# A change to a kernel

A Trainium2 kernel in Tile. Each change is traced through the code before it is run; then its result is given, and at the end why.

## The inputs

From the reference program:

~~~python
D_MODEL = 1024
BATCH = 1
SEQ = 512
DEPTH = 2
RW_HEADS = 8
RW_HEAD = 64
RW_DIM = RW_HEADS * RW_HEAD
RW_LORA_W = 64
RW_LORA_A = 64
RW_LORA_G = 128
RW_SPLITS = [RW_DIM, 2 * RW_DIM, 3 * RW_DIM, 3 * RW_DIM + RW_LORA_W,
             3 * RW_DIM + RW_LORA_W + RW_LORA_A]
SG_GROUPS = 4
SG_CHUNK = 128
SG_GROUP_DIM = 128
SG_DIM = SG_GROUPS * SG_GROUP_DIM
AB_SHIFT_DIM = 3 * RW_DIM + RW_LORA_W + RW_LORA_A + RW_LORA_G
AB_IN_DIM = AB_SHIFT_DIM + 2 * SG_DIM
AB_MIX_DIM = RW_DIM + SG_DIM
MLA_HEADS = 16
MLA_Q_RANK = 256
MLA_KV_RANK = 256
MLA_NOPE = 64
MLA_ROPE = 32
MLA_V = 64
MLA_QK = MLA_NOPE + MLA_ROPE
MLA_IN_DIM = MLA_Q_RANK + MLA_KV_RANK + MLA_ROPE
MLA_MIX_DIM = MLA_HEADS * MLA_V
ROPE_THETA = 10000.0
Q_BLOCK = 128
MEM_LEN = 256
XA_HEADS = 4
XA_HEAD = D_MODEL // XA_HEADS
MOE_GROUPS = 4
MOE_PER_GROUP = 8
MOE_EXPERTS = MOE_GROUPS * MOE_PER_GROUP
MOE_TOPK = 2
MOE_FF = 512
MOE_BLOCK = 128
DN_ALPHA = (2 * DEPTH) ** 0.25
LN_EPS = 1e-5
RMS_EPS = 1e-6
~~~

The reference program's inputs, by name, type and shape:

~~~text
x: float32 [1, 512, 1024]
mem: float32 [1, 256, 1024]
ab_w_in: float32 [1, 1024, 2816]
ab_mu: float32 [1, 1792]
rw_w0: float32 [1, 512]
rw_w2: float32 [1, 64, 512]
rw_a0: float32 [1, 512]
rw_a2: float32 [1, 64, 512]
rw_g2: float32 [1, 128, 512]
rw_k_k: float32 [1, 512]
rw_k_a: float32 [1, 512]
rw_r_k: float32 [1, 8, 64]
rw_gn_g: float32 [1, 512]
rw_gn_b: float32 [1, 512]
sg_ln_g: float32 [1, 4, 128]
sg_ln_b: float32 [1, 4, 128]
sg_ws: float32 [1, 4, 128, 128]
sg_b: float32 [1, 4, 128]
ab_w_out: float32 [1, 1024, 1024]
mla_w_in: float32 [1, 1024, 544]
mla_q_norm: float32 [1, 256]
mla_kv_norm: float32 [1, 256]
mla_wq_b: float32 [1, 256, 1536]
mla_wkv_b: float32 [1, 256, 2048]
mla_w_out: float32 [1, 1024, 1024]
ln1_g: float32 [2, 1024]
ln1_b: float32 [2, 1024]
xa_wq: float32 [2, 1024, 1024]
xa_wkv: float32 [2, 1024, 2048]
xa_wo: float32 [2, 1024, 1024]
ln2_g: float32 [2, 1024]
ln2_b: float32 [2, 1024]
moe_w_group: float32 [2, 1024, 4]
moe_b_group: float32 [2, 4]
moe_w_expert: float32 [2, 1024, 32]
moe_b_expert: float32 [2, 32]
moe_w_gate: float32 [2, 32, 1024, 512]
moe_w_up: float32 [2, 32, 1024, 512]
moe_w_down: float32 [2, 32, 512, 1024]
ln3_g: float32 [2, 1024]
ln3_b: float32 [2, 1024]
~~~

## The kernel

This version passes the check below. Parts that the changes do not touch are left out, as marked.

~~~python
import math
from contextlib import ExitStack, contextmanager
from itertools import islice
import numpy as np
import concourse.bass as bass
import concourse.tile as tile
from concourse import mybir
from concourse.bass import IndirectOffsetOnAxis
F32 = mybir.dt.float32
F32R = mybir.dt.float32r
BF16 = mybir.dt.bfloat16
I32 = mybir.dt.int32
# ... lines 13 to 16 left out
DRAM = bass.MemoryType.DRAM
P = 128
T = 512
NT = T // P
D = 1024
KD = D // P
NE = 32
FF = 512
# ... lines 25 to 32 stand in the diff
    def __init__(self, nc, tc, A, out):
        self.nc, self.tc, self.A, self.out = nc, tc, A, out
        self.rings, self.nsplit = [], 4
        self.lo_eng = nc.vector
        self.keys, self.vals = {}, {}
        self.kept = None
    @contextmanager
    def psums(self, name, **tags):
        with self.tc.tile_pool(name="ps_" + name, bufs=1, space=PSUM, reuse_waits="tile") as ps:
            self.ps, self.pst = ps, tags
            yield
    def keep_psums(self, name, **tags):
        self.kept = ExitStack()
        self.kept.enter_context(self.psums(name, **tags))
    def psum(self, tag, name="ps"):
        return self.ps.tile([P, 512], F32, name=name, tag=tag, bufs=self.pst[tag])
    def pool(self, st, name, side="right"):
        with self.tc.high_priority():
            return st.enter_context(self.tc.tile_pool(name=name, bufs=1, side=side, reuse_waits="tile"))
    def ring(self, st, name, n, at=0):
# ... lines 53 to 57 left out
    def wtile(self, name="wc", dt=F32):
        p, tag, n = r = self.rings.pop(0)
        if n:
            self.rings.append(r)
        return p.tile([P, 2048], dt, name=name, tag=tag, bufs=n or 1)
# ... lines 63 to 66 left out
    def low(self):
        if isinstance(self.lo_eng, list):
            self.lo_eng.append(self.lo_eng.pop(0))
            return self.lo_eng[-1]
        return self.lo_eng
    def wchunk(self, src, shape, name="wc"):
        t = self.wtile(name)
# ... lines 74 to 81 left out
    def gain(self, pool, n, l, tiles=(None, None)):
        return [self.bcast(pool, self.A[f"{n}_{x}"][l], D, f"ln{x}", t=t) for x, t in zip("gb", tiles)]
# ... lines 84 to 89 left out
    def rsqrt(self, *args, **kw):
        return run(self.rsqrt_steps(*args, **kw))
    def rsqrt_steps(self, pool, v, n, eps, name, scale=1.0, op1=ALU.add):
        V = self.nc.vector
# ... lines 94 to 96 left out
        V.tensor_scalar(x, v, scale, eps, op0=ALU.mult, op1=op1)
        yield
        yi = y.bitcast(I32)
        V.tensor_scalar(yi, x.bitcast(I32), 1, None, op0=ALU.logical_shift_right)
# ... lines 101 to 119 left out
        V = self.nc.vector
# ... lines 121 to 126 left out
    def layer_norm(self, *args, **kw):
        run(self.layer_norm_steps(*args, **kw))
    def layer_norm_steps(self, t, scale, g, b, share=256, src=None):
        V, S_, G_ = self.nc.vector, self.nc.scalar, self.nc.gpsimd
        m, r, nm = scale
        c = D - share
        w = slice(c, D)
# ... lines 134 to 136 left out
        parts = [slice(j, min(j + 512, c)) for j in range(0, c, 512)]
        for j, s in enumerate(parts):
            x = src[j][:, :s.stop - s.start] if src else t[:, s]
            V.scalar_tensor_tensor(t[:, s], x, m, g[:, s], op0=ALU.subtract, op1=ALU.mult)
# ... lines 141 to 145 left out
    def tile(self, *args, **kw):
        return self.pool.tile(*args, **kw)
def interleave(*gens):
    gens = [g if isinstance(g, tuple) else (g, 1) for g in gens]
    while gens:
        left = []
        for g, n in gens:
            try:
                for _ in range(n):
                    next(g)
# ... lines 156 to 163 left out
def split(k, hi, lo, src, eng=None):
    k.nc.scalar.copy(hi, src)
    (eng or k.low()).tensor_tensor(lo, src, hi.bitcast(F32), op=ALU.subtract)
def wsplit(k, sp, src, a, n=1024):
    if k.nsplit == 0:
        t = k.wtile("ws", F32R)
        hv, lv = (x.rearrange("p (a b) -> p a b", a=a) for x in (t[:, :n], t[:, n:2 * n]))
# ... lines 171 to 174 left out
    hv = hi[:, :n].rearrange("p (a b) -> p a b", a=a)
# ... lines 176 to 213 left out
def proj_tm(k, sp, w, c0, xh, xl, ntok, tag, consume, by_token=False, order=(0, 1), fine=False):
    nc = k.nc
    pieces, ps = [], {}
    def mm(i, c, wh, wl):
        if i not in ps:
            ps[i] = k.psum(tag, name="ptm")
        for kk in range(2):
            kc = c * 2 + kk
            s = slice(i * P, (i + 1) * P)
            (lh, ll), j = (xh[kc // 4], kc % 4) if isinstance(xh, list) else ((xh, xl), kc)
            mm3(nc, ps[i], lh[:, j, s], ll[:, j, s], wh[:, kk, :], wl[:, kk, :], kc == order[0] * 4, kc == order[1] * 4 + 3)
    for half in order:
        raw = k.wchunk(w[half * 512:(half + 1) * 512, c0:c0 + 512].rearrange("(k p) n -> p k n", p=P),
                       (4, 512), name="wt")
        for q in range(2):
            wh, wl = wsplit(k, sp, raw[:, q * 2:q * 2 + 2, :], 2)
            if by_token:
                pieces.append((half * 2 + q, wh, wl))
# ... lines 232 to 243 left out
def run(gen):
    while True:
        try:
            next(gen)
        except StopIteration as e:
            return e.value
def end_with(k, op, mem, n, stack):
    for i in range(n):
        if i == n - 4:
            k.lo_eng = k.nc.gpsimd
            next(mem)
            k.lo_eng = k.nc.vector
        if i == n - 1:
            k.lo_eng = k.nc.gpsimd
            next(mem)
            k.lo_eng = k.nc.vector
        next(op)
    run(op)
    stack.close()
    k.lo_eng = [k.nc.gpsimd, k.nc.vector]
    run(mem)
    k.lo_eng = k.nc.vector
def out_proj(k, pool, sp, w, yh, yl, gb, tags="ab", order=(0, 1), route=False, fine=False):
    nc = k.nc
    V = nc.vector
    st = [k.ln_stats(pool, i) for i in range(NT)]
    for half in range(2):
        s = slice(half * 512, (half + 1) * 512)
        def consume(i, ps):
            V.scalar_tensor_tensor(k.h[:, i, s], k.h[:, i, s], ALPHA, ps, op0=ALU.mult, op1=ALU.add)
            V.bn_stats(st[i][:, half], k.h[:, i, s])
            if half == 1:
                scale = k.ln_scale(pool, st[i], f"ln_{i}")
                if route:
                    k.router.step(i, scale, *gb)
# ... lines 279 to 281 left out
def memory_keys(k, l, pool, place, mh, ml, tag):
    nc = k.nc
    k.keys[l] = k.dram.tile([P, 4, 1024], F32, name=f"keys{l}")
    t = {}
    def store(h):
        nc.scalar.dma_start(k.keys[l][:, h], t.pop(h).bitcast(F32))
    def consume(b, ps):
        h, kk = divmod(b, 2)
        if kk == 0:
            if h:
                store(h - 1)
            t[h] = place(h)
        v = t[h].rearrange("p (j k n) -> p j k n", j=2, k=2)
        split(k, v[:, 0, kk], v[:, 1, kk], ps[:, :256], nc.vector)
        if b == KD - 1:
            store(h)
    return proj_cm(k, pool, k.A["xa_wkv"][l], 0, D, mh, ml, 256, tag, consume)
def memory_kv(k, l, place, sp, tag):
    nc, A = k.nc, k.A
    mh, ml = (place(n).rearrange("p (k n) -> p k n", k=KD) for n in ("mh", "ml"))
    load_split(k, A["memT"], mh, ml, KD, 256)
    yield
    if l not in k.keys:
        yield from memory_keys(k, l, sp, lambda h: place("keys", h), mh, ml, tag)
    k.vals[l] = k.dram.tile([P, 4, 2, 2, 256], F32, name=f"vals{l}")
    done = []
    def store():
        while done:
            h, i, v = done.pop(0)
            for j in range(2):
                nc.sync.dma_start(k.vals[l][:, h:h + 2, j, i], v[j].bitcast(F32).rearrange("p (h d) -> p h d", h=2))
    for half in range(2):
        def consume(i, ps):
            if half == 1 or i == 0:
                store()
            v = [place(n) for n in ("vh", "vl")]
            split(k, *v, ps, nc.vector)
            done.append((2 * half, i, v))
        yield from proj_tm(k, sp, A["xa_wkv"][l], D + half * 512, mh, ml, 2, tag, consume)
# ... lines 321 to 328 stand in the diff
    for b, _ in enumerate(memory_keys(k, l, None, lambda h: p.tile([P, D], F32R, name=f"kTe{h}", tag=f"last{h % 2}", bufs=1), mh, ml, tag)):
        if b == 3:
            k.lo_eng = k.nc.vector
    k.lo_eng, k.nsplit = k.nc.vector, 4
def cross_attention(k, l, rs):
    nc, tc, A, c = k.nc, k.tc, k.A, k.cst
    V = nc.vector
    M = 256
    NH, HD = 4, 256
    scale = HD ** -0.5
    with ExitStack() as st:
        if k.kept is None:
            k.keep_psums(f"xa{l}", a=4, b=4)
        st.push(k.kept)
        k.kept = None
# ... lines 344 to 346 left out
        if l not in k.vals:
            n = {"mh": 2048, "ml": 2048, "keys": 1024, "vh": 512, "vl": 512}
            run(memory_kv(k, l, lambda what, h=0: base.tile([P, n[what]], F32R, name="m" + what, bufs=1), base, "a"))
        kv = {}
        def load(h):
            kv[h] = [kvp.tile([P, 2, 2, 256], F32R, name=n, tag=n, bufs=2) for n in ("kT", "vm")]
            nc.gpsimd.dma_start(kv[h][0].rearrange("p j k n -> p (j k n)"), k.keys[l][:, h])
            nc.gpsimd.dma_start(kv[h][1], k.vals[l][:, h])
        load(0), load(1)
        with ExitStack() as s2:
# ... lines 357 to 361 left out
            gb = [base.tile([P, D], F32, name=n) for n in ("lng", "lnb")]
# ... lines 363 to 365 left out
            def consume(b, ps):
# ... lines 367 to 370 left out
                V.scalar_tensor_tensor(lo, ps, -scale, hi.bitcast(F32), op0=ALU.mult, op1=ALU.subtract)
            qgen = proj_cm(k, base, A["xa_wq"][l], 0, D, hh, hl, T, "a", consume)
            def scores(h, i2):
# ... lines 374 to 380 left out
                V.tensor_reduce(mx, ps.rearrange("p (j m) -> p j m", j=2), axis=AX.X, op=ALU.min)
# ... lines 382 to 387 left out
            def values(h):
# ... lines 389 to 399 left out
                for m in range(2):
                    t = [pool.tile([P, T], F32R, name=f"pT{m}", tag=n, bufs=2) for n in ("ph", "pl")]
                    split(k, *t, pp[m], V)
                    pT.append(t)
                return pT
            def heads_out(h, pT):
                for d in range(2):
                    po = k.psum("a" if h + 1 < NH else "b", name="po")
                    for m in range(2):
                        v = [kv[h][1][:, j, m, d * P:(d + 1) * P] for j in range(2)]
                        mm3(nc, po, *v, *pT[m], m == 0, m == 1)
                    split(k, oh[:, 2 * h + d], ol[:, 2 * h + d], po)
            ln = []
            op = out_proj(k, base, base, A["xa_wo"][l], oh, ol, ln, route=rs is not None)
            k.nsplit = 0
            next(qgen), next(qgen)
            k.nsplit = 4
            ln += k.gain(base, "ln2", l, gb)
            for h in range(NH):
                scores(h, 0), scores(h, 1)
                fill = qgen if h + 1 < NH else op
                next(fill)
                pT = values(h)
                next(fill)
# ... lines 424 to 426 left out
            run(qgen)
        sk.close()
        if rs is not None:
            k.ring(rs, f"ringC{l}", 4)
            k.router = Router(k, rs, k.pool(st, f"xa{l}r"), l, "a")
        run(op)
        if rs is not None:
            k.router.finish()
class Router:
    def __init__(self, k, rs, tmp, l, tag):
# ... lines 437 to 448 stand in the diff
        for j, n in enumerate(("ln2_g", "ln2_b")):
            nc.sync.dma_start(self.gb[j * KD:(j + 1) * KD, :], A[n][l].rearrange("(k p) -> k p", p=P))
        self.rb = k.bcast(tmp, A["moe_rb"][l], 36, "rb")
        self.ln = {}
        for n in range(EARLY):
            k.ring(rs, f"ring{l}{n}", 1, at=len(k.rings))
    def copy(self, i):
        return self.p.tile([P, KD, P], F32, name=f"hT{i}", tag=f"last{i % 2}", bufs=1)
    def weights(self):
        k, nc, V = self.k, self.k.nc, self.k.nc.vector
        pt = k.psum(self.tag, name="pgb")
        nc.tensor.transpose(pt[:, :2 * KD], self.gb, k.cst["ident"][:2 * KD, :2 * KD])
        col = self.tmp.tile([P, 2 * KD], F32, name="gbcol")
        V.tensor_copy(col, pt[:, :2 * KD])
        w = self.w2
        for j in range(2):
            V.tensor_tensor(w[:, :, j * 36:j * 36 + 36], self.wr, col[:, j * KD:(j + 1) * KD, None].to_broadcast([P, KD, 36]), op=ALU.mult)
        ps = k.psum(self.tag, name="pwgb")
        for kk in range(KD):
            nc.tensor.matmul(ps[:, :72], k.cst["one"], w[:, kk, :], start=(kk == 0), stop=(kk == KD - 1))
        self.sg = self.tmp.tile([P, 36], F32, name="sg")
        V.tensor_copy(self.sg, ps[:, :36])
        self.sb = self.tmp.tile([P, 36], F32, name="sb")
        V.tensor_tensor(self.sb, ps[:, 36:72], self.rb, op=ALU.add)
        self.wg = self.tmp.tile([P, KD, 36], F32, name="wg")
        nc.gpsimd.tensor_copy(self.wg, w[:, :, :36])
    def turn(self, i):
        k, nc = self.k, self.k.nc
        hT = self.hT[i] = self.hT[i] if i in self.hT else self.copy(i)
        for q in range(2):
            pt = k.psum(self.tag, name="ptr")
            for j in range(4):
                kk = q * 4 + j
                nc.tensor.transpose(pt[:, j * P:(j + 1) * P], k.h[:, i, kk * P:(kk + 1) * P], k.cst["ident"])
            nc.scalar.copy(hT[:, q * 4:q * 4 + 4, :], pt.rearrange("p (a b) -> p a b", a=4))
# ... lines 484 to 496 stand in the diff
        hT = self.hT.pop(i)
        for kk in range(KD):
            nc.tensor.matmul(pl[:, :36], hT[:, kk, :], self.wg[:, kk, :], start=(kk == 0), stop=(kk == KD - 1))
        (m, r, nm), g, b = self.ln[i]
        V.scalar_tensor_tensor(self.L[:, i], pl[:, :36], r, self.sb, op0=ALU.mult, op1=ALU.add)
        V.scalar_tensor_tensor(self.L[:, i], self.sg, nm, self.L[:, i], op0=ALU.mult, op1=ALU.add)
    def accumulate(self, i):
        self.k.nc.scalar.activation(self.k.h[:, i], self.k.h[:, i], AF.Copy, scale=ALPHA)
    def step(self, i, scale, g, b):
        self.ln[i] = (scale, g, b)
        if i == 0:
            self.weights()
            return
        self.turn(i - 1)
# ... lines 511 to 524 stand in the diff
    for name, v in parts:
        a = np.asarray(v).reshape(-1, P).T
        CV[name] = off
        off += a.shape[1]
        cols.append(a)
    return np.ascontiguousarray(np.concatenate(cols, 1))
for _n, _o in (("mu", 0), ("w0", 14), ("a0", 18), ("k_k", 22), ("k_a", 26), ("r_k", 30)):
    CV[_n] = _o
NCV = 34
def mix_constants():
# ... lines 535 to 540 left out
    first = [np.tile((np.arange(T) % P != 0), (P, 1)), sel8.reshape(P, -1), p[:, None] <= p[None, :],
# ... lines 542 to 544 left out
    return [np.concatenate([np.asarray(a, np.float32) for a in x], 1) for x in (first, loop)]
MIXA, MIXB = mix_constants()
DECAY = math.exp(-0.5)
def mixer(k):
    nc, tc, A, c = k.nc, k.tc, k.A, k.cst
    V, S_, G_, E = nc.vector, nc.scalar, nc.gpsimd, nc.tensor
# ... lines 551 to 553 left out
    with ExitStack() as st:
# ... lines 555 to 557 left out
        KR = rw.tile([P, 4, 2, T], F32, name="KR")
# ... lines 559 to 567 left out
        def col(name, i):
            return cv[:, CV[name] + i:CV[name] + i + 1]
        with ExitStack() as s1:
            s1.enter_context(k.psums("mix", a=4, b=4))
            pool = k.pool(s1, "mx1")
# ... lines 573 to 581 left out
            def tmp(name):
                return pool.tile([P, T], F32, name=name, tag="tmp", bufs=5)
            def shifted(dst, ps, i):
                S_.activation(dst, ps, AF.Copy, scale=omu[:, i:i + 1])
                V.scalar_tensor_tensor(dst[:, 1:], ps[:, 0:T - 1], col("mu", i), dst[:, 1:], op0=ALU.mult, op1=ALU.add)
# ... lines 587 to 589 left out
            def gates():
                for p in range(4):
                    for t, nm, r in ((vv[:, p], "w0", slice(0, 64)), (Bn[:, p], "a0", slice(64, 128))):
                        ps = k.psum("a", name="plora")
                        E.matmul(ps, wa2[r, p * P:(p + 1) * P], wa[r, :], start=True, stop=True)
                        last = S_.activation(t, ps, AF.Sigmoid, bias=col(nm, p))
                return last
            def decay(p):
                sg = vv[:, p]
                cs, wm1 = tmp("cs"), tmp("wm1")
# ... lines 600 to 602 left out
                V.tensor_tensor(c3, c3, WM[:, p, :, None].to_broadcast([P, NT, P]), op=ALU.subtract)
                V.tensor_tensor(wm1, cs, sg, op=ALU.subtract)
# ... lines 605 to 609 left out
            def take_k(p, ps):
                shifted(Kh[:, p], ps, 4 + p)
                sq = tmp("sq")
                S_.activation(sq, Kh[:, p], AF.Square, scale=col("k_k", p))
# ... lines 614 to 616 left out
            def load():
# ... lines 618 to 620 left out
                for kk in range(KD):
                    split(k, xh[:, kk, :], xl[:, kk, :], raw[:, kk, :])
                V.tensor_scalar(omu, cv[:, CV["mu"]:CV["mu"] + 14], -1.0, 1.0, op0=ALU.mult, op1=ALU.add)
                V.tensor_scalar(oka, cv[:, CV["k_a"]:CV["k_a"] + 4], -1.0, 1.0, op0=ALU.mult, op1=ALU.add)
            run(proj_cm(k, pool, w_in, 1536, P, xh, xl, T, "b", lora, load=load))
# ... lines 626 to 630 left out
            next(kgen)
            last = gates()
# ... lines 633 to 635 left out
            for p in range(4):
                if p:
                    next(kgen)
                with tc.issue_after(last.ins):
                    decay(p)
            run(kgen)
# ... lines 642 to 796 left out
            pr, fl = prep(), filler()
# ... lines 798 to 809 left out
        with ExitStack() as s2:
# ... lines 811 to 820 left out
            def tl(shape, name, bufs=1, p=pool):
                return p.tile([P] + shape, F32, name=name, tag=name, bufs=bufs)
            def chunk(q):
                return slice(q * P, (q + 1) * P)
            def front(q):
                qs = chunk(q)
                F, VT = tl([8, 512], "F", 2), tl([512], "VT", 2)
                X0, X = tl([8, 128], "X0"), tl([8, 128], "X", 2)
# ... lines 829 to 867 left out
            def back(q):
                qs = chunk(q)
                F, VT, X, bv = st_[q]
# ... lines 871 to 915 left out
            def tail(q):
# ... lines 917 to 935 left out
                pg = k.psum("b", name="pg")
# ... lines 937 to 960 left out
            def place(n, h=0):
                if n == "keys":
                    if not keys:
                        keys.append(rw.tile([P, 4096], F32R, name="mkeys", tag="KR", bufs=1))
# ... lines 965 to 989 left out
def mla(k):
    nc, tc, A, c = k.nc, k.tc, k.A, k.cst
    V = nc.vector
    NH = 16
    with ExitStack() as st:
        k.keep_psums("mla", a=4, b=4)
        pool = k.pool(st, "mla")
        rt = pool.tile([P, ROPE.shape[1]], F32, name="rope")
# ... lines 998 to 1080 left out
        for j in range(2):
            pr = k.psum("b", name="prow")
# ... lines 1083 to 1102 left out
        def group(hg):
# ... lines 1104 to 1107 left out
            for i in range(NT):
                ps = k.psum("a", name="pv")
                s = slice(i * P, (i + 1) * P)
# ... lines 1111 to 1115 left out
        def prep(h):
# ... lines 1117 to 1122 left out
            if h % 2 == 0:
                kh, kl = kvp[hg]
                w = slice((g // 2) * P, (g // 2 + 1) * P)
# ... lines 1126 to 1128 left out
                for par, rows in ((0, slice(0, 64)), (1, slice(64, 128))):
                    V.tensor_tensor(kE[par][m % NB][rows, :], ps[rows, :], rrow[rows, :], op=ALU.mult)
            qh, ql = qp[h // 4]
            w = slice((h % 4) * P, (h % 4 + 1) * P)
# ... lines 1133 to 1138 left out
        def scores(h, i):
# ... lines 1140 to 1145 left out
            V.tensor_reduce(mx, ps[:, :n], axis=AX.X, op=ALU.min)
# ... lines 1147 to 1155 left out
        def turn(h, i):
            n = (i + 1) * P
            pe, sm = pes.pop((h, i))
            if i == 0:
                pTs[h] = p2.tile([P, NT, T], F32, name="pT", tag="pT", bufs=2)
            pt = k.psum("b", name="ppt")
            for b in range(i + 1):
                nc.tensor.transpose(pt[:, b * P:(b + 1) * P], pe[:, b * P:(b + 1) * P], c["ident"])
            nc.scalar.copy(pTs[h][:, 0:i + 1, i * P:(i + 1) * P], pt[:, :n].rearrange("p (a b) -> p a b", b=P))
        def values(h):
            hg, g = divmod(h, 8)
            j, m = h % 2, h // 2
            if j == 0:
                pos[m] = k.psum("a", name="po")
            po, pT = pos[m], pTs.pop(h)
            for b in range(NT):
                nc.tensor.matmul(po[j * 64:(j + 1) * 64, b * P:], vt[hg][:, b, g * 64:(g + 1) * 64], pT[:, b, b * P:],
                                 start=(b == 0), stop=(b == NT - 1))
            if j == 1:
                split(k, oh[:, m, :], ol[:, m, :], pos.pop(m))
        units = [(h, i) for h in range(NH) for i in range(NT)]
        prep(0)
        for n in range(len(units) + 5):
# ... lines 1179 to 1185 left out
            if 3 <= n < len(units) + 3:
                turn(*units[n - 3])
# ... lines 1188 to 1193 left out
        mem = memory_kv(k, 1, lambda what, h=0: mm[:, int(what == "ml")] if what in ("mh", "ml")
# ... lines 1195 to 1210 left out
ROPE = rope_tables()
# ... lines 1212 to 1218 left out
    out[:, 0::2] = np.concatenate([nope, pe, sw], -1)[:, 0::2]
    out[:, 1::2] = np.concatenate([pe, sw, nope], -1)[:, 1::2]
    return out.reshape(256, 2048)
class WorkTiles:
    PLACES = {"wy": ("yh0", "yh1", "yl0", "yl1"), "wc": ("C",)}
    def __init__(self, k, pool):
# ... lines 1225 to 1231 stand in the diff
                if name in names:
                    t = self.pool.tile([P, 2048], dt, name=place, tag=place, bufs=1)
                    self.views.update((x, t[:, j * 512:(j + 1) * 512]) for j, x in enumerate(names))
                    return self.views[name]
            self.views[name] = self.pool.tile([P, n], dt, name=name, tag=name, bufs=1)
        return self.views[name]
# ... lines 1238 to 1250 left out
class ExpertWeights:
    def __init__(self, k, l):
        self.k, self.l = k, l
        todo = [(2 * pr + j, what, half) for pr in range(NE // 2) for what in "gud" for half in range(2) for j in range(2)]
        n = len(k.rings)
        self.todo = iter(todo[:7] + todo[8:10] + todo[12:n] + todo[7:8] + todo[10:12] + todo[n:])
        self.ready, self.order, self.last = {}, [], []
        for _ in range(n):
            self.load()
    def load(self):
        k, A, l = self.k, self.k.A, self.l
        key = e, what, half = next(self.todo)
        self.order.append(key)
        name = f"w{what}{l}_{e}_{half}"
        if what == "d":
            src = A["moe_w_down"][l, e].rearrange("(p k) d -> p k d", p=P)[:, half * 2:half * 2 + 2]
            if e < NE - 2 or half == 0:
                self.ready[key] = k.wchunk(src, (2, D), name=name)
                return
            self.ready[key] = k.wtile(name).rearrange("p (a b) -> p a b", a=2)
            self.last.append((self.ready[key], src))
            if len(self.last) == 2:
                for kk in range(2):
                    for t, x in self.last:
                        k.nc.sync.dma_start(t[:, kk], x[:, kk])
        else:
            w = A["moe_w_gate"] if what == "g" else A["moe_w_up"]
            src = w[l, e].rearrange("(p k) f -> p k f", p=P)[:, half * 4:half * 4 + 4]
            self.ready[key] = k.wchunk(src, (4, FF), name=name)
    def take(self, *key):
        if key not in self.ready:
            self.load()
        return self.ready.pop(key)
    def load_until_spare(self):
        rings, size = self.k.rings, len(self.k.rings)
        used = [j for j in range(size) if self.order[j - size] not in self.ready]
        for _ in range(max(j for j in used if rings[j][2] == 1)):
            self.load()
# ... lines 1289 to 1295 stand in the diff
        if name in kept or name in ("rhs0", "rhs1"):
            return (keep if name in kept else pool).tile([P] + list(shape), dt, name=name)
        return (early if name in first else late)(shape, dt)
    V = nc.vector
    L = k.router.L
    gl = L[:, :, 0:4]
    gm = tl([NT], "gm")
    V.tensor_reduce(gm, gl, axis=AX.X, op=ALU.max)
# ... lines 1304 to 1306 left out
    def firsts(x, mb, n, name):
        eq, run = tl([NT, n], name + "e"), tl([NT, n], name + "r")
        V.tensor_tensor(eq, x, mb, op=ALU.is_equal)
        V.tensor_tensor_scan(flat(run), c[f"two{n}"], flat(eq), 0.0, op0=ALU.mult, op1=ALU.add)
        return run
    lim = firsts(gl, gmb, 4, "g")
    V.tensor_scalar(lim, lim, 1.0, 2 * BIG, op0=ALU.is_equal, op1=ALU.mult)
    sel = tl([NT, 4, 8], "sel")
    V.scalar_tensor_tensor(sel, lim[:, :, :, None].to_broadcast([P, NT, 4, 8]), BIG,
                           L[:, :, 4:36].rearrange("p i (g e) -> p i g e", g=4), op0=ALU.subtract, op1=ALU.min)
    sel = sel.rearrange("p i g e -> p i (g e)")
    oo = tl([2, NT, NE], "o32")
    o32 = [oo[:, j] for j in range(2)]
    ohb = tl([NT, NE], "ohb", BF16)
    m = []
    for j in range(2):
        mj = tl([NT], f"m{j}")
        V.tensor_reduce(mj, sel, axis=AX.X, op=ALU.max)
        f = firsts(sel, mj[:, :, None].to_broadcast([P, NT, NE]), NE, f"x{j}")
        if j == 1:
            V.scalar_tensor_tensor(ohb, f, 1.0, o32[0], op0=ALU.is_equal, op1=ALU.add)
        V.tensor_scalar(o32[j], f, 1.0, None, op0=ALU.is_equal)
        if j == 0:
            V.scalar_tensor_tensor(sel, o32[0], -3 * BIG, sel, op0=ALU.mult, op1=ALU.add)
        m.append(mj)
    pr = k.psum("g", name="prank")
    nc.tensor.matmul(pr[:, :(NT + 1) * NE], c["oneb"], c["slotsb"], start=True, stop=False)
    nc.tensor.matmul(pr[:, :NT * NE], c["ltb"], flat(ohb), start=False, stop=False)
    for j in range(NT):
        nc.tensor.matmul(pr[:, (j + 1) * NE:(NT + 1) * NE], c["oneb"], ohb[:, j:j + 1].to_broadcast([P, NT - j, NE]),
                         start=False, stop=(j == NT - 1))
    p3 = pr[:, :(NT + 1) * NE].rearrange("p (i n) -> p i n", n=NE)
    key = tl([2, NT], "key")
    tm = tl([2, NT, NE], "tm")
# ... lines 1341 to 1348 stand in the diff
    rt.update(R=R)
    gs = tl([NT, 4], "gs")
    V.tensor_tensor(gs, gl, gmb, op=ALU.subtract)
    ge = tl([NT, 4], "gx")
    nc.scalar.activation(ge, gs, AF.Exp)
    pg = tl([NT], "pg")
    V.tensor_reduce(pg, ge, axis=AX.X, op=ALU.add)
    V.reciprocal(pg, pg)
    ex = tl([NT], "ex")
    V.tensor_tensor(ex, m[1], m[0], op=ALU.subtract)
    nc.scalar.activation(ex, ex, AF.Exp)
    vals = [tl([NT, 2], f"val{j}") for j in range(2)]
    for j in range(2):
        nc.scalar.copy(vals[j][:, :, 0], c["tokid"])
    gt = [v[:, :, 1] for v in vals]
    V.tensor_scalar(gt[0], ex, 1.0, None, op0=ALU.add)
    V.reciprocal(gt[0], gt[0])
    V.tensor_tensor(gt[0], gt[0], pg, op=ALU.mult)
    V.tensor_tensor(gt[1], gt[0], ex, op=ALU.mult)
    rowoh = hot([NT, P])
    ptb = k.psum("y", name="ptab")
    n = 0
    for j in range(2):
        poh = tl([NT, 16], f"poh{j}")
        V.tensor_reduce(poh, o32[j].rearrange("p i (a b) -> p i a b", b=2), axis=AX.X, op=ALU.add)
        tp = tl([NT, 16], f"tp{j}")
        V.tensor_tensor(tp, poh, c["iota"][:, None, 0:16].to_broadcast([P, NT, 16]), op=ALU.mult)
        row = tl([NT], f"row{j}")
        V.tensor_reduce(row, tp, axis=AX.X, op=ALU.add)
        V.scalar_tensor_tensor(row, row, -2.0 * SPAN, key[:, j], op0=ALU.mult, op1=ALU.add)
        V.tensor_tensor(rowoh, c["code"][:, None, :].to_broadcast([P, NT, P]),
                        row[:, :, None].to_broadcast([P, NT, P]), op=ALU.is_equal)
        rhs = tl([NT, 16, 2], f"rhs{j}")
        V.tensor_tensor(rhs, poh[:, :, :, None].to_broadcast([P, NT, 16, 2]),
                        vals[j][:, :, None, :].to_broadcast([P, NT, 16, 2]), op=ALU.mult)
        for i in range(NT):
            nc.tensor.matmul(ptb[:, :32], rowoh[:, i, :], rhs[:, i].rearrange("p a b -> p (a b)"),
# ... lines 1386 to 1411 stand in the diff
        for i in range(NT):
            k.nc.vector.tensor_scalar(self.C[:, i * P:(i + 1) * P], k.cst["iota"], self.tab()[:, 0:1], -1.0 - i * P,
                                      op0=ALU.subtract, op1=ALU.is_equal)
# ... lines 1415 to 1428 stand in the diff
        for q in range(2):
            pt = k.psum("t", name="px")
            for j in range(4):
                kk = q * 4 + j
                nc.tensor.transpose(pt[:, j * P:(j + 1) * P], self.xg[:, kk::KD], k.cst["ident"])
            nc.vector.tensor_copy(self.xT[:, q * 4:q * 4 + 4, :], pt.rearrange("p (a b) -> p a b", a=4))
    def first(self, what):
        k, nc, col = self.k, self.k.nc, self.col
        M = P // col
        self.ps[what] = ps = k.psum("g", name="p" + what)
        for half in range(2):
            w = [self.wts(j, what, half) for j in range(col)]
            for kk in range(4):
                for j in range(col):
                    nc.tensor.matmul(ps[j * M:(j + 1) * M, :], self.xT[:, half * 4 + kk, j * M:(j + 1) * M],
                                     w[j][:, kk, :], start=(half == 0 and kk == 0), stop=(half == 1 and kk == 3))
        if what == "g":
            self.hh = self.hidden()
            nc.scalar.activation(self.hh, ps, AF.Silu)
        else:
            nc.vector.tensor_mul(self.hh, self.hh, ps)
    def turn_hidden(self):
        k, nc = self.k, self.k.nc
        pt = k.psum("t", name="ph")
        for j in range(4):
            nc.tensor.transpose(pt[:, j * P:(j + 1) * P], self.hh[:, j::FD], k.cst["ident"])
        self.hT = self.hh.rearrange("p (i n) -> p i n", n=P)
        nc.vector.tensor_copy(self.hT, pt.rearrange("p (a b) -> p a b", a=4))
    def second(self):
        k, nc, col = self.k, self.k.nc, self.col
        M = P // col
        py = [k.psum("y", name=f"py{n}") for n in range(2)]
        for half in range(2):
            w = [self.wts(j, "d", half) for j in range(col)]
            for kk in range(2):
                for n in range(2):
                    for j in range(col):
                        nc.tensor.matmul(py[n][j * M:(j + 1) * M, :], self.hT[:, half * 2 + kk, j * M:(j + 1) * M],
                                         w[j][:, kk, n * 512:(n + 1) * 512],
                                         start=(half == 0 and kk == 0), stop=(half == 1 and kk == 1))
        self.y = []
        for n in range(2):
            yh, yl = (self.work(f"{x}{n}", F32R) for x in ("yh", "yl"))
            nc.scalar.activation(yh, py[n], AF.Copy, scale=self.tab()[:, 1:2])
            nc.vector.scalar_tensor_tensor(yl, py[n], self.tab()[:, 1:2], yh.bitcast(F32), op0=ALU.mult, op1=ALU.subtract)
            self.y.append((yh, yl))
    def scattered(self, i, n, ps, start):
        yh, yl = self.y[n]
        for y, last in ((yh, False), (yl, True)):
            self.k.nc.tensor.matmul(ps, self.C[:, i * P:(i + 1) * P], y, start=start and not last, stop=last)
    def combine(self, first=0, tags="cccccccc"):
        k = self.k
        for m, tag in enumerate(tags):
            i, n = first + m // 2, m % 2
            s = slice(n * 512, (n + 1) * 512)
            pc = k.psum(tag, name="pc")
            self.scattered(i, n, pc, True)
            k.nc.vector.tensor_add(k.h[:, i, s], k.h[:, i, s], pc)
def overflow(k, pool, work, l, rt):
    nc, tc, A, c = k.nc, k.tc, k.A, k.cst
    V = nc.vector
    cap = CAP
    NB = 16
    def tl(shape, name, dt=F32):
        return pool.tile([P] + list(shape), dt, name="o" + name)
    cnt = rt["R"][:, NT]
    nb = tl([NE], "nb")
    V.tensor_scalar(nb, cnt, float(cap), None, op0=ALU.is_gt)
# ... lines 1497 to 1501 left out
    V.tensor_tensor(base, inc, nb, op=ALU.subtract)
    nt = tl([1], "nt", I32)
    V.tensor_copy(nt, inc[:, NE - 1:NE])
    R = rt["R"][:, :NT]
    t = tl([NT, NE], "t")
    V.tensor_scalar(t, R, float(cap), -1.0e6, op0=ALU.is_lt, op1=ALU.mult)
    V.scalar_tensor_tensor(t, R, -float(cap), t, op0=ALU.add, op1=ALU.add)
    b128 = tl([NE], "b128")
    V.tensor_scalar(b128, base, 128.0, None, op0=ALU.mult)
    V.tensor_tensor(t, t, b128[:, None, :].to_broadcast([P, NT, NE]), op=ALU.add)
    key = tl([2, NT], "key")
    tm = tl([NT, NE], "tm")
    for j in range(2):
        V.tensor_tensor(tm, rt["o32"][j], t, op=ALU.mult)
        V.tensor_reduce(key[:, j], tm, axis=AX.X, op=ALU.add)
# ... lines 1517 to 1519 left out
    with tc.For_i(0, n, 1):
        c128 = tl([1], "c128")
        V.tensor_scalar(c128, cur, 128.0, None, op0=ALU.mult)
        koff = tl([2, NT], "koff")
        V.tensor_scalar(koff, key, c128, None, op0=ALU.subtract)
        le = tl([NE], "le")
        V.tensor_scalar(le, inc, cur, None, op0=ALU.is_le)
        ex = tl([1], "ex")
        V.tensor_reduce(ex, le, axis=AX.X, op=ALU.add)
        V.tensor_scalar(ex, ex, float(l * NE), None, op0=ALU.add)
        wi = tl([2, KD], "wi")
        V.scalar_tensor_tensor(wi[:, 0], ex.to_broadcast([P, KD]), float(D), c["krow"], op0=ALU.mult, op1=ALU.add)
        V.scalar_tensor_tensor(wi[:, 1, :FD], ex.to_broadcast([P, FD]), float(FF), c["frow"], op0=ALU.mult, op1=ALU.add)
        V.tensor_copy(wi[:, 1, FD:], wi[:, 1, :KD - FD])
        wx = tl([2, KD], "wx", I32)
        V.tensor_copy(wx, wi)
        po = k.psum("t", name="povt")
        m = 0
        for j in range(2):
            for i in range(NT):
                oh = pool.tile([P, P], F32, name="ooh", tag="ooh", bufs=2)
                V.tensor_scalar(oh, c["iota"], koff[:, j, i:i + 1], None, op0=ALU.is_equal)
                nc.tensor.matmul(po[:, :2], oh, rt["vals"][j][:, i, :], start=(m == 0), stop=(m == 7))
# ... lines 1543 to 1548 stand in the diff
            src = A[{"g": "moe_w_gate", "u": "moe_w_up", "d": "moe_w_down"}[what]]
            for kk in range(nk):
                col = half * nk + kk
                nc.gpsimd.indirect_dma_start(
# ... lines 1553 to 1561 stand in the diff
    V = nc.vector
    h = k.h
    with ExitStack() as st:
        st.enter_context(k.psums(f"moe{l}", g=2, t=2, y=2, c=2))
        sp = st.enter_context(ExitStack())
        pool = k.pool(sp, f"moe{l}")
        rp = k.pool(sp, f"rt{l}")
        rt = {}
        n = len(k.rings)
        for j in range(EARLY, RD):
            k.ring(rs, f"ring{l}{j}", 1, at=n)
# ... lines 1573 to 1593 stand in the diff
                x.first("g")
                x.first("u")
                if n:
                    X[n - 1].combine(0, "ccyy")
                if n == len(X) - 2:
# ... lines 1599 to 1611 stand in the diff
        def accumulator(i):
            sums[i] = [k.psum("cgty"[i], name=f"pacc{i}") for n in range(2)]
            for n in range(2):
                nc.tensor.matmul(sums[i][n], k.cst["ident"], h[:, i, n * 512:(n + 1) * 512], start=True, stop=False)
        accumulator(0)
        x.second()
        x.scatter()
        g = k.bcast(pool, A["ln3_g"][l], D, "g3", t=work.get("xT"))
        b = k.bcast(pool, A["ln3_b"][l], D, "b3", tag="xg")
        if filler:
            next(filler)
# ... lines 1623 to 1627 left out
        mv = [rp.tile([P, 2, 2], F32, name=f"mv3_{j}", tag=f"mv3_{j}") for j in range(2)]
        def stats(j):
            for i in range(2 * j, 2 * j + 2):
                st3 = k.ln_stats(rp, i)
# ... lines 1632 to 1636 left out
        def scales(j):
            r = yield from k.rsqrt_steps(rp, mv[j][:, :, 1], 2, 1e-5, f"ln3_{j}")
            nm = rp.tile([P, 2], F32, name=f"nm3_{j}", tag=f"nm3_{j}")
# ... lines 1640 to 1642 left out
        def norms(j):
            for i in range(2 * j, 2 * j + 2):
                yield from k.layer_norm_steps(h[:, i, :], scale[j][i % 2], g, b, src=sums[i], share=448 if last else 256)
                if last:
                    nc.sync.dma_start(k.out[i * P:(i + 1) * P, :], h[:, i, :])
        scale = {}
        with tc.manual_schedule(engines={mybir.EngineType.SP, mybir.EngineType.DVE}) if last else ExitStack():
            run(stats(0))
            interleave((scales(0), 2), stats(1))
            interleave((scales(1), 2), norms(0))
            run(norms(1))
        if filler:
            run(filler)
CST = {}
def constants():
    parts = []
    off = 0
    def add(name, a):
        nonlocal off
        a = np.asarray(a, np.float32).reshape(P, -1)
        CST[name] = (off, a.shape[1])
        off += a.shape[1]
        parts.append(a)
# ... lines 1666 to 1669 left out
    add("iota", np.tile(p, (P, 1)))
    e = np.arange(NE)
    add("code", np.tile(p // CAP * SPAN + p % CAP, (P, 1)))
    add("slot", np.tile(e * SPAN, (P, 1)))
    add("slots", np.tile(np.concatenate([np.tile(e * SPAN / P, NT), 0 * e]), (P, 1)))
# ... lines 1675 to 1681 left out
def build(nc, tc, A, out, phases):
    k = B(nc, tc, A, out)
    with ExitStack() as st:
        k.dram = st.enter_context(tc.tile_pool(name="dram", bufs=1, space=DRAM))
        k.st = st
        k.const = k.pool(st, "const", side="left")
        ct = k.const.tile([P, CONST.shape[1]], F32, name="cst")
        k.cst = {n: ct[:, o:o + s] for n, (o, s) in CST.items()}
        for n in ("lt", "one", "slots"):
            k.cst[n + "b"] = k.const.tile([P, CST[n][1]], BF16, name=n + "b")
        def load_constants():
            nc.sync.dma_start(ct, A["cst"])
            for n in ("lt", "one", "slots"):
                nc.vector.tensor_copy(k.cst[n + "b"], k.cst[n])
# ... lines 1696 to 1698 left out
        k.h = k.const.tile([P, NT, D], F32, name="h")
        k.ring(st, "ringA", 2)
        for ph in phases:
# ... lines 1702 to 1705 left out
            elif ph[0] == "moe":
                with ExitStack() as rs:
                    k.ring(rs, "ringC", 4)
                    with k.psums("rt", a=4), ExitStack() as tmp:
                        tp = k.pool(tmp, "rtest")
                        k.router = Router(k, rs, tp, ph[1], "a")
                        one, zero = (tp.tile([P, D], F32, name=n) for n in ("ones", "zeros"))
                        nc.vector.memset(one, 1.0)
                        nc.vector.memset(zero, 0.0)
                        for i in range(NT):
                            k.router.step(i, (zero[:, :1], one[:, :1], zero[:, :1]), one, zero)
                        k.router.finish()
# ... lines 1718 to 1732 left out
            elif ph[0] == "store":
# ... lines 1734 to 1754 left out
def kernel(**inputs):
# ... lines 1756 to 1759 left out
    for n, v in host_layout(inputs).items():
        arrays[f"in_{n}_dram"] = v
        A[n] = nc.dram_tensor(f"in_{n}_dram", v.shape, mybir.dt.from_np(v.dtype), kind="ExternalInput").ap()
# ... lines 1763 to 1767 left out
~~~

## The check

Each version is built for the chip and then run in the instruction-level simulator with its race detector on. The run must end, and the outputs must be finite and agree with the reference within bounds. A version can fail by a data race, a semaphore race, a deadlock, NaN or inf, wrong values, a read of memory that it has not written, or a refusal by the build. The simulator fills memory that was never written with NaN and refuses most reads of bytes that still belong to an earlier tile. Tile gives a tile its slot at its first write; tiles of one tag take their slots in the order in which the code first writes them, while other ready work may be reordered; a deadlock over slots is found when the kernel is built. The race detector takes semaphore waits and drains, with what follows from them, as order. Queue order serves between TensorE's matmuls and transposes, except in the row-tile case below; on another engine it does not order a compute instruction's write after an earlier compute instruction's read, whatever the distance. It also counts as data races, when nothing orders them, two engines on one PSUM bank and 32-partition quadrant, reads included; two matmuls from different row tiles of one tiling mode into one bank and quadrant; and two Pool instructions in which different Q7 cores both read or both write the same 16 partitions, the cores being counted from each operand's start partition. A wait on an engine's compute instruction covers its earlier compute instructions. Most reads of SBUF or PSUM bytes last written under another tensor's name are refused, padding included.

## Change 1, to the kernel above

~~~diff
--- before.py
+++ after.py
@@ -25,8 +25,8 @@
 FD = FF // P
 CAP = 64
 SPAN = 1024
-RD = 7
-EARLY = 2
+RD = 10
+EARLY = 5
 ALPHA = 4 ** 0.25
 BIG = 1.0e30
 class B:
@@ -321,8 +321,7 @@
     store()
 def early_keys(k, l, tag):
     p = k.router.p
-    mh, ml = (p.tile([P, (NT - 1) * D], F32R, name=n, tag=t, bufs=1)[:, :KD * 256].rearrange("p (k n) -> p k n", k=KD)
-              for n, t in (("mh", "hhi"), ("ml", "hlo")))
+    mh, ml = (k.wtile(n, F32R).rearrange("p (k n) -> p k n", k=KD) for n in ("mh", "ml"))
     k.lo_eng, k.nsplit = k.nc.gpsimd, 0
     load_split(k, k.A["memT"], mh, ml, KD, 256)
     yield
@@ -437,12 +436,13 @@
         self.k, self.tag, self.tmp = k, tag, tmp
         nc, A = k.nc, k.A
         self.p = p = k.pool(rs, f"hs{l}", side="left")
-        hhi = p.tile([P, NT - 1, D], F32R, name="hhi")
         self.L = p.tile([P, NT, 36], F32, name="L")
         self.hT = {0: self.copy(0)}
         v = self.copy(1).rearrange("p a b -> p (a b)")
-        hlo = p.tile([P, NT - 1, D], F32R, name="hlo")
-        k.hhi, k.hlo = ([t[:, i] for i in range(NT - 1)] for t in (hhi, hlo))
+        k.rows = k.dram.tile([1 + T, D], F32, name=f"rows{l}")
+        zero = tmp.tile([P, KD], F32, name="zero")
+        nc.vector.memset(zero, 0.0)
+        nc.scalar.dma_start(k.rows[0:1].rearrange("o (p k) -> (o p) k", k=KD), zero)
         self.wr, self.w2 = (v[:, o:o + KD * n].rearrange("p (k n) -> p k n", k=KD) for o, n in ((0, 36), (KD * 36, 72)))
         self.gb = v[:2 * KD, KD * 108:KD * 108 + P]
         nc.sync.dma_start(self.wr, A["moe_wr"][l].rearrange("(k p) n -> p k n", p=P))
@@ -484,13 +484,8 @@
     def norm(self, i, share=256):
         k = self.k
         k.layer_norm(k.h[:, i, :], *self.ln[i], share=share)
-    def split(self, i):
-        k = self.k
-        if i == NT - 1:
-            for j, t in enumerate((k.hhi, k.hlo)):
-                t.append(self.p.tile([P, D], F32R, name=f"last{j}", tag=f"last{j}", bufs=1))
-        k.nc.scalar.copy(k.hhi[i], k.h[:, i])
-        k.nc.gpsimd.tensor_tensor(k.hlo[i], k.h[:, i], k.hhi[i].bitcast(F32), op=ALU.subtract)
+    def store(self, i):
+        self.k.nc.scalar.dma_start(self.k.rows[1 + i * P:1 + (i + 1) * P], self.k.h[:, i])
     def logits(self, i):
         k, nc, V = self.k, self.k.nc, self.k.nc.vector
         pl = k.psum(self.tag, name="plog")
@@ -511,14 +506,14 @@
         if i >= 2:
             self.logits(i - 2)
         self.norm(i - 1)
-        self.split(i - 1)
+        self.store(i - 1)
     def finish(self):
         n = NT - 1
         self.turn(n)
         self.logits(n - 1)
         self.logits(n)
         self.norm(n, D)
-        self.split(n)
+        self.store(n)
 CV = {}
 def cvec_layout(parts):
     cols, off = [], 0
@@ -1225,7 +1220,6 @@
         self.pool, self.views = pool, {}
         k.rings += [(pool, n, 0) for n in self.PLACES]
         self.early, self.late = self.scratch("xg", D), self.scratch("xT", D)
-        self.get("G", F32R)
     def get(self, name, dt=F32, n=512):
         if name not in self.views:
             for place, names in self.PLACES.items():
@@ -1289,7 +1283,7 @@
 def routing(k, pool, keep, work, rt, l):
     nc, A, c = k.nc, k.A, k.cst
     h = k.h
-    kept = ("tab", "key", "R", "o32", "val0", "val1")
+    kept = ("tab", "idx", "key", "R", "o32", "val0", "val1")
     first = ("ge", "gr", "sel", "x0e", "x0r", "x1e", "x1r", "ohb", "tm")
     early, late, hot = work.early, work.late, work.scratch("hh", FF)
     def tl(shape, name, dt=F32):
@@ -1341,8 +1335,6 @@
     V.tensor_tensor(tm.rearrange("p j i n -> p j (i n)"), oo.rearrange("p j i n -> p j (i n)"),
                     pr[:, None, :NT * NE].to_broadcast([P, 2, NT * NE]), op=ALU.mult)
     V.tensor_reduce(key.rearrange("p j i -> p (j i)"), tm.rearrange("p j i n -> p (j i) n"), axis=AX.X, op=ALU.add)
-    rt.update(key=key, o32=o32)
-    yield
     R = tl([NT + 1, NE], "R")
     V.tensor_tensor(R[:, :NT], p3[:, :NT], c["slot"][:, None, :].to_broadcast([P, NT, NE]), op=ALU.subtract)
     V.tensor_copy(R[:, NT], p3[:, NT])
@@ -1386,26 +1378,18 @@
                              start=(n == 0), stop=(n == 7))
             n += 1
     tab = tl([16, 2], "tab")
-    V.tensor_copy(tab, ptb[:, :32].rearrange("p (a b) -> p a b", b=2))
-    rt.update(tab=tab, vals=vals)
+    pt2 = ptb[:, :32].rearrange("p (a b) -> p a b", b=2)
+    idx = tl([16], "idx", I32)
+    V.tensor_copy(idx, pt2[:, :, 0])
+    V.tensor_copy(tab, pt2)
+    rt.update(key=key, o32=o32, tab=tab, idx=idx, vals=vals)
 class ExpertRows:
-    def __init__(self, k, pool, work, key, first, rows, tab, wts, col):
-        self.k, self.pool, self.key, self.first_row, self.rows = k, pool, key, first, rows
-        self.tab, self.wts, self.col = tab, wts, col
+    def __init__(self, k, pool, work, tab, idx, wts, col):
+        self.k, self.pool = k, pool
+        self.tab, self.idx, self.wts, self.col = tab, idx, wts, col
         self.work = work.get
         self.hidden = lambda: work.get("hh")
         self.ps = {}
-    def select(self):
-        k, pool, V = self.k, self.pool, self.k.nc.vector
-        io, off = self.rows, self.key
-        if self.first_row != 0.0:
-            off = pool.tile([P, 2, NT], F32, name="koff", tag="koff", bufs=2)
-            V.tensor_scalar(off, self.key, self.first_row, None, op0=ALU.subtract)
-        self.G = G = self.work("G", F32R).rearrange("p (i n) -> p i n", n=P)
-        for i in range(NT):
-            V.tensor_scalar(G[:, i], io, off[:, 0, i:i + 1], None, op0=ALU.is_equal)
-            r = V.scalar_tensor_tensor(G[:, i], io, off[:, 1, i:i + 1], G[:, i].bitcast(F32), op0=ALU.is_equal, op1=ALU.add)
-        return r
     def scatter(self):
         k = self.k
         self.C = self.work("C", F32R)
@@ -1415,14 +1399,8 @@
     def gather(self):
         k, nc = self.k, self.k.nc
         self.xg = self.pool.tile([P, D], F32, name="xg", tag="xg", bufs=1)
-        for n in range(2):
-            s = slice(n * 512, (n + 1) * 512)
-            pg = k.psum("t", name="pg")
-            for i in range(NT):
-                for hv, last in ((k.hhi, False), (k.hlo, True)):
-                    nc.tensor.matmul(pg, self.G[:, i, :], hv[i][:, s], start=(i == 0 and not last), stop=(i == NT - 1 and last))
-            r = nc.scalar.copy(self.xg[:, s], pg)
-        return r
+        nc.gpsimd.indirect_dma_start(out=self.xg, out_offset=None, in_=k.rows[:, :],
+                                     in_offset=IndirectOffsetOnAxis(ap=self.idx(), axis=0))
     def turn(self):
         k, nc = self.k, self.k.nc
         self.xT = self.work("xT", n=D).rearrange("p (i n) -> p i n", n=P)
@@ -1543,6 +1521,8 @@
                 m += 1
         tg = tl([2], "tg")
         V.tensor_copy(tg, po[:, :2])
+        ti = tl([1], "ti", I32)
+        V.tensor_copy(ti, po[:, 0:1])
         def wts(j, what, half):
             nk, nf = (2, D) if what == "d" else (4, FF)
             v = k.same_tile("wo").rearrange("p (a b) -> p a b", a=nk)
@@ -1553,9 +1533,9 @@
                     out=v[:, kk, :], out_offset=None, in_=src.rearrange("l e r f -> (l e r) f"),
                     in_offset=IndirectOffsetOnAxis(ap=wx[:, 1 if what == "d" else 0, col:col + 1], axis=0))
             return v
-        x = ExpertRows(k, pool, work, key, c128, c["iota"], lambda: tg, wts, 1)
+        x = ExpertRows(k, pool, work, lambda: tg, lambda: ti, wts, 1)
         x.hidden = lambda: x.xg[:, :FF]
-        x.select(), x.scatter(), x.gather(), x.turn(), x.first("g"), x.first("u"), x.turn_hidden(), x.second(), x.combine()
+        x.scatter(), x.gather(), x.turn(), x.first("g"), x.first("u"), x.turn_hidden(), x.second(), x.combine()
         V.tensor_scalar(cur, cur, 1.0, None, op0=ALU.add)
 def moe(k, rs, l, last, filler=None):
     nc, tc, A = k.nc, k.tc, k.A
@@ -1573,21 +1553,16 @@
         work = WorkTiles(k, pool)
         st.enter_context(tc.manual_schedule(engines={mybir.EngineType.SP}))
         W = ExpertWeights(k, l)
-        X = [ExpertRows(k, pool, work, None, 2.0 * SPAN * pr, k.cst["code"], lambda pr=pr: rt["tab"][:, pr],
+        X = [ExpertRows(k, pool, work, lambda pr=pr: rt["tab"][:, pr], lambda pr=pr: rt["idx"][:, pr:pr + 1],
                         lambda j, what, half, pr=pr: W.take(2 * pr + j, what, half), 2)
              for pr in range(NE // 2)]
         with ExitStack() as s1:
-            route = routing(k, k.pool(s1, f"rtt{l}"), rp, work, rt, l)
-            next(route)
-            for x in X:
-                x.key = rt["key"]
-            with tc.issue_after(X[0].select().ins):
-                gathered = X[0].gather()
-                run(route)
-            with tc.issue_after(gathered.ins):
-                for i in range(NT):
-                    k.router.accumulate(i)
+            routing(k, k.pool(s1, f"rtt{l}"), rp, work, rt, l)
+            X[0].gather()
+            for i in range(NT):
+                k.router.accumulate(i)
             X[0].turn()
+            X[1].gather()
         with tc.manual_schedule(engines={mybir.EngineType.PE}):
             for n, x in enumerate(X):
                 more = n + 1 < len(X)
@@ -1599,13 +1574,13 @@
                     X[n - 1].combine(2, "cccc")
                     W.load_until_spare()
                     overflow(k, pool, work, l, rt)
-                if more:
-                    X[n + 1].select(), X[n + 1].gather()
                 x.turn_hidden()
                 if n and n != len(X) - 2:
                     X[n - 1].combine(2, "cccc")
                 if more:
                     X[n + 1].turn()
+                    if n + 2 < len(X):
+                        X[n + 2].gather()
                     x.second()
                     x.scatter()
         sums = {}
~~~

### Trace

1. The diff, hunk by hunk.
 - `RD` 7→10 and `EARLY` 2→5: three more early one-slot rings, and still five late ones.
 - `early_keys`: `mh`, `ml` come from `k.wtile`, not the tags `hhi`/`hlo`.
 - `Router.__init__`: `hhi`/`hlo` go; a DRAM tile `rows` [513, 1024] and a `zero` tile stored to row 0 arrive.
 - `split(i)` becomes `store(i)`, a scalar-queue DMA of `k.h[:, i]`; `step` and `finish` call it.
 - `WorkTiles`: the tile `G` goes.
 - `routing`: it loses its `yield` and keeps a new int32 `idx` [P, 16].
 - `ExpertRows`: `select` goes; `gather` is one indirect DMA into `xg` (tag `xg`, `bufs=1`).
 - `overflow`: new `ti` [P, 1] int32, and no `select`.
 - `moe`: `X[0].gather()`, `X[0].turn()`, `X[1].gather()` precede the loop; inside it `X[n + 2].gather()` follows `X[n + 1].turn()`.

2. Does SBUF grow past its room? `hhi` and `hlo` held 3·1024·4 = 12288 bytes each, 24576 together. Three added rings of 2048·4 = 8192 bytes come to 24576. `G` frees 2048 in the moe pool; `idx` takes 64 bytes and `zero` 32 before padding. The sums balance, though the total is not printed.

3. Are the gathered rows the right ones? `scatter` compares `iota - tab[:,0]` with `-1 - i*P`, so a table entry is the token number plus one, and an empty entry is 0. `store(i)` writes rows `1 + i*P` to `(i+1)*P`, and row 0 gets 1·128·8 = 1024 zeros. For i = 0 that is rows 1..128; for i = 3, rows 385..512. All 513 rows are written before the first gather, and the indices agree.

4. Is the stored value the normalised one? `step` runs `self.norm(i - 1)` and then `self.store(i - 1)`; `finish` runs `norm(n, D)` and then `store(n)`. `accumulate` scales `k.h` in place afterwards, a write after the DMA's read, which the framework tracks. The gather names `k.rows[:, :]`, so it depends on every store. Queue order need not be relied on.

5. Is `idx` legal? `V.tensor_copy(idx, pt2[:, :, 0])` is VectorE reading PSUM and writing SBUF. The values are whole numbers up to 512. `rt["idx"][:, pr:pr + 1]` is [P, 1], the form that the `wx` offsets already have. The indirect DMA is on GpSimd, where the Trainium skill's "DMA: Bandwidth & Descriptors" puts indirect transfers.

6. Does `ExpertWeights` still line up with the rings? Assuming one entry per ring slot (`ring` is left out), there are 2 + 2 + 4 + 10 = 18, plus two places: n = 20. The initial order is todo 0–6, 8, 9, 12–19, 7, 10, 11, all of 0..19, so entries 10 and 11 again fall on `wy` and `wc`. From `todo[20]` on, `take` loads on demand. At n = 14, after `first("u")`, entries up to 14·12 + 7 = 175 are taken and nothing is ready. `load_until_spare` then loads at most 15 of the 16 left, each into a consumed slot. No fault appears here.

7. Can `mh`/`ml` be overtaken in the ring? `memT` needs two raw tiles of 4·256 = 1024. The key weights need 4 raw tiles, and with `nsplit` 0 another 8 `ws` tiles. With `mh` and `ml` that makes 16 takes on 18 entries, so `mh` is not met again. The bodies of `load_split` and `proj_cm` are left out, so the count is tentative.

8. Who holds the one `xg` slot in the loop? Before it, `X[0].gather()` writes `xg`, `X[0].turn()` reads it, and `X[1].gather()` writes the next tile.
 - n = 0: `X[1].turn()` reads, then `X[2].gather()` writes.
 - n = 7: `X[8].turn()`, then `X[9].gather()`.
 - n = 13: `X[14].turn()`, then `if n + 2 < len(X)` is 15 < 16, so `X[15].gather()` runs. The slot now holds rows for X[15].
 - n = 14: `more` is true, but `X[15].turn()` stands near the end of the trip.
 Between plain pairs each gather follows its predecessor's turn, so the ordinary rotation is sound.

9. What stands between `X[15].gather()` and `X[15].turn()`? On trip n = 14 the condition `if n == len(X) - 2` holds (16 − 2 = 14). It calls `overflow(k, pool, work, l, rt)` before `x.turn_hidden()` and `X[n + 1].turn()`. `overflow` builds `ExpertRows(k, pool, ...)` with the same `pool`, and its `x.gather()` executes `self.pool.tile([P, D], F32, name="xg", tag="xg", bufs=1)`. Is that a different slot? No: pool, tag and `bufs=1` are the same.

10. Can that slot be freed in time? The overflow tile's first write is the indirect DMA inside `tc.For_i(0, n, 1)`. It needs the release of X[15]'s `xg`, and that release waits on all its accessors, among them the transposes `self.xg[:, kk::KD]` of `X[15].turn()`. Those come after the loop in the code. The PE is under `manual_schedule`, so they cannot move ahead, and the loop's contents are not mixed with outside work. The loop waits for the turn and the turn waits for the loop.

11. Could the trip count be zero at run time and hide this? The body is built regardless, and slots are allotted at build. Did the old order have the cycle? There `X[n + 1].select(), X[n + 1].gather()` stood after the overflow block, so at n = 14 the last `xg` was X[14]'s, already turned. Prefetching one pair further created the overlap.

12. Do other overflow buffers suffer likewise? `xT` is free, because `x14` finished `first("u")`. `hh` is live, but `x.hidden` redirects to `x.xg`. `yh`/`yl` and `C` of X[13] are spent by `combine(2, "cccc")`. Only `xg` conflicts.

13. Weighing: row indices, stores, ring counts and dtypes hold as far as they are printed. The certain fault is the single `xg` slot, held by X[15] across `overflow`, on every schedule and in each MoE layer. The build should report a slot deadlock before anything is simulated.

Verdict before the run: it deadlocks (chance of passing: 4 in 100).

### Result

The version deadlocked.

~~~text
DeadlockException: Deadlock detected!
Tile xg_6657 (needed by I-6597, BassTileLoopBlock from kernel.py::1498) is waiting for a slot of tag 'xg' (without tag= or offset=, a tile's tag is its name) of pool 'moe0' (bufs=1); all of that tag's slots are held by xg_6407.
If the tiles on a line above must be live at the same time, raise bufs= for their tag or give some of them another tag.
  line 1739, in kernel: with tile.TileContext(nc) as tc:
~~~

## Trying a fix

Steps 8 to 10 found this fault: `xg_6657` is the `overflow` tile, wanted by loop block `I-6597`; `xg_6407` is the tile of `X[15]`, holding the one slot of `xg` in `moe0`. Only that last prefetch has to wait until `overflow` is done.

~~~diff
--- before.py
+++ after.py
@@ -1575,4 +1575,5 @@
                     W.load_until_spare()
                     overflow(k, pool, work, l, rt)
+                    X[n + 1].gather()
                 x.turn_hidden()
                 if n and n != len(X) - 2:
@@ -1580,5 +1581,5 @@
                 if more:
                     X[n + 1].turn()
-                    if n + 2 < len(X):
+                    if n + 3 < len(X):
                         X[n + 2].gather()
                     x.second()
~~~

Trip 12 still gathers `X[14]`, trip 13 turns it and gathers nothing, and trip 14 gathers `X[15]` after the overflow loop and before its turn. So the slot is free for the loop, every pair is gathered once, and no space is added. The remaining risk is a second fault that the deadlock hid, most likely in the left-out code around `early_keys` and its ring tiles. Chance of passing: 75 in 100.

The patched version passed the check.

The run confirms that the slot cycle on `xg` is gone and that no second fault hid behind it, at least for the check; the patched version was not run on a chip. The patch cures the fault for the check. It gives up one prefetch: the rows of `X[15]` are no longer fetched ahead of trip 14 and of `overflow`. A tag of its own for the `overflow` tile would be another place, at 4096 bytes per partition whose room is not shown.

## Why change 1 failed

The rule that decides the case is in the message: tiles of a tag share its `bufs` slots, and this tag has one. The slot passes on only after the last use of the tile that holds it, and here that use stood behind a block that needed the same slot. Before the change, the gather of the last pair stood after the call of `overflow`, so the rows held before the loop had already been turned.

On a chip. The build stops while the instructions are being ordered, so no program exists and nothing reaches a chip.

The trace in hindsight. The forecast before the first run was right. Steps 8 to 10 decided it, and they hold. The recount agrees: 14·12 + 7 = 175 as the last index taken, 192 − 176 = 16 entries left, and 24576 bytes on both sides. Step 6 assumed one entry per ring slot while `ring` is left out, and step 7 leaned on the left-out `load_split` and `proj_cm` bodies. The failing build settles neither, nor the row indices of step 3; the patched version, which leaves those lines alone, shows them acceptable to the check.

To carry over. When a gather into a one-slot tag is moved a trip earlier, follow that slot through the special trips as well: work that stands between the new write and its last read and cannot be moved behind that read, such as the loop in `overflow` here, must not ask for the same tag of the same pool.
